# A change to a kernel

A Trainium2 kernel in raw Bass. Each change is traced through the code before it is run; then its result is given, and at the end why.

## The inputs

From the reference program:

~~~python
D_MODEL = 1024
BATCH = 1
SEQ = 256
DEPTH = 2
DEC_BATCH = 8
DEC_SEQ = 4
PAST_LEN = 1024
PAGE_SIZE = 128
N_MIXERS = 2
N_RET_LAYERS = (DEPTH + 1) // 2
N_MOBA_LAYERS = DEPTH // 2
RET_HEADS = 4
RET_DK = 256
RET_DV = 512
RET_CHUNK = 128
RET_QK = RET_HEADS * RET_DK
RET_V = RET_HEADS * RET_DV
MOBA_HEADS = 8
MOBA_DH = 128
MOBA_W = MOBA_HEADS * MOBA_DH
MOBA_BLOCK = 256
MOBA_TOPK = 3
MOBA_QBLK = 16
EPS = 1e-6
NEG = -1e30
kernel_name = "retnet_moba_hybrid_step"
_drawn_inputs = setup_inputs
def setup_inputs(seed: int = 0) -> dict:
    key = jax.random.key(seed)
    ks = jax.random.split(key, 20)
    n_pages = PAST_LEN // PAGE_SIZE
    used = DEC_BATCH * n_pages
    n_pool = used + max(1, used // 4)
    f32 = jnp.float32
    D = D_MODEL
    nrm = lambda k, shape, s: jax.random.normal(k, shape, f32) * s
    page_table = jax.random.permutation(ks[0], n_pool)[:used].reshape(DEC_BATCH, n_pages).astype(jnp.int32)
    return {
        "x_prompt": nrm(ks[1], (BATCH, SEQ, D), 1.0),
        "x_sample": nrm(ks[2], (DEC_BATCH, DEC_SEQ, D), 1.0),
        "c_prompt": nrm(ks[3], (BATCH, D), 1.0),
        "c_sample": nrm(ks[4], (DEC_BATCH, D), 1.0),
        "state_ret": nrm(ks[5], (N_RET_LAYERS, DEC_BATCH, RET_HEADS, RET_DK, RET_DV), 0.1),
        "cache_k": nrm(ks[6], (N_MOBA_LAYERS, n_pool, PAGE_SIZE, MOBA_HEADS, MOBA_DH), 1.0),
        "cache_v": nrm(ks[7], (N_MOBA_LAYERS, n_pool, PAGE_SIZE, MOBA_HEADS, MOBA_DH), 1.0),
        "page_table": page_table,
        "norm_g": 1.0 + nrm(ks[8], (DEPTH, D), 0.02),
        "w_ada": nrm(ks[9], (DEPTH, D, 3 * D), 0.5 * D ** -0.5),
        "b_ada": nrm(ks[10], (DEPTH, 3 * D), 0.02),
        "w_ret_in": nrm(ks[11], (N_RET_LAYERS, D, 2 * RET_QK + 2 * RET_V), D ** -0.5),
        "ret_gn_g": 1.0 + nrm(ks[12], (N_RET_LAYERS, RET_HEADS, RET_DV), 0.02),
        "w_ret_out": nrm(ks[13], (N_RET_LAYERS, RET_V, D), RET_V ** -0.5),
        "w_moba_in": nrm(ks[14], (N_MOBA_LAYERS, D, 4 * MOBA_W), D ** -0.5),
        "moba_q_g": 1.0 + nrm(ks[15], (N_MOBA_LAYERS, MOBA_DH), 0.02),
        "moba_k_g": 1.0 + nrm(ks[16], (N_MOBA_LAYERS, MOBA_DH), 0.02),
        "w_moba_out": nrm(ks[17], (N_MOBA_LAYERS, MOBA_W, D), MOBA_W ** -0.5),
    }
def setup_inputs(seed=0):
    import zlib
    import numpy as np
    out = dict(_drawn_inputs(seed))
    spreads = {}
    factors = {}
    for name, (base, spread) in spreads.items():
        noise = np.random.default_rng([zlib.crc32(name.encode()), seed]).standard_normal(out[name].shape)
        drawn = base * np.exp(spread * noise) if base else spread * noise
        out[name] = __import__('jax').numpy.asarray(drawn.astype(out[name].dtype))
    for name, factor in factors.items():
        out[name] = (out[name] * factor).astype(out[name].dtype)
    return out
~~~

## The kernel

This version passes the check below. Parts that the changes do not touch are left out, as marked.

~~~python
from contextlib import ExitStack
import numpy as np
import concourse.bass as bass
from concourse import mybir
F32 = mybir.dt.float32
F32R = mybir.dt.float32r
I32 = mybir.dt.int32
ALU = mybir.AluOpType
ACT = mybir.ActivationFunctionType
AX_X = mybir.AxisListType.X
P = 128
D = 1024
KT = D // P
CH = 512
NP = 256
NS = 8
TS = 4
ROWS = NP + NS * TS
RH, DK, DV = 4, 256, 512
MH, DH = 8, 128
# ... lines 21 to 38 left out
def const_table():
# ... lines 40 to 72 left out
    slope = 2.0 ** (-8.0 * (2 * g + h2 + 1.0) / MH)
    kpos = (np.arange(PAGES)[:, None] * P + np.arange(32)[None, :]).reshape(-1)
    put("alibi", -slope[:, None] * (PAST + q[:, None] - kpos[None, :] - 32 * ii[:, None]))
    s, key = np.arange(NS), np.arange(32)
    ok = ((ii[:, None, None] == 0) & (key[None, None, :] // TS == s[None, :, None])
          & (key[None, None, :] % TS <= q[:, None, None]))
# ... lines 79 to 85 stand in the diff
def stream_units():
    units = [("ada", 0, c) for c in ADA_FIRST]
    for h in range(RH):
        units += [("ret", h, 0), ("ret", h, 1), ("ret", h, 2)]
        units += [("ada",) + x for x in ADA_AT.get(h, ())]
        units += [("state", h, 0), ("state", h, 1)]
    units += [("rout", 0, 0), ("rout", 0, 1)] + [("ada", 1, c) for c in ADA_FIRST[:3]]
# ... lines 93 to 95 left out
    for s in range(NS):
        units += [("k", s, 0), ("k", s, 1)]
        if s == NS - 1:
            units.append(("mout", 0, 0))
        if s == 0:
            units.append(("moba", 6, 0))
        if s == 1:
            units.append(("v", 0, 1))
# ... lines 104 to 112 stand in the diff
        plan[label] = (bank, count[bank])
        count[bank] += 1
    def misc(label):
        use(label, 6 + turn["misc"] % 2)
        turn["misc"] += 1
    def pair(a, b):
        k = 2 * (turn["pair"] % 2)
        turn["pair"] += 1
        use(a, k)
        use(b, k + 1)
# ... lines 123 to 183 left out
    def prompt_values(h):
        use(("pP", h), 1)
        use(("pO", h), 2)
    def g_chunk(c, tiles):
        for n in tiles:
            if n == 0:
                use(("part", "moba", c), 4)
            use(("row", "moba", c, n), 3 * n)
            if n == 1:
                use(("row", "moba", c, 2), 5)
    use(("pS", 0), 0)
# ... lines 195 to 222 stand in the diff
        use(("row", "mout", c, 2), 5)
    return plan
def build(nc, t):
# ... lines 226 to 230 left out
    for n, (kind, a, b) in enumerate(units):
# ... lines 232 to 234 left out
    with ExitStack() as ctx:
# ... lines 236 to 242 left out
        X = sb("x_rows", [P, 3, D])
        mod_at = -(-nc.sbuf_base // 32) * 32
        mod = sb("modulation", [P, 3, 2, D])
        hT_at = -(-nc.sbuf_base // 32) * 32
        hT = sb("h_turned", [P, KT, ROWS])
        norm_b = sb("norm_gain", [P, D])
# ... lines 249 to 289 left out
        L1, end1 = place(spec1)
        h_rows = arena[:, 0:3 * D].rearrange("p (a b) -> p a b", a=3)
# ... lines 292 to 294 left out
        squares = arena[:, end1 - 9 * P:end1 - 9 * P + CH]
        gains = arena[:, end1 - 2 * DH:end1].rearrange("p (a b) -> p a b", a=2)
        GT = norm_b[:, 0:MH * 32].rearrange("p (a b) -> p a b", a=MH)
        oT = norm_b[:, 256:512].rearrange("p (a b) -> p a b", a=MH)
        py = [L1["py"], norm_b[:, 512:768].rearrange("p (a b) -> p a b", a=2)]
        kbT = norm_b[:, :].rearrange("p (a b) -> p a b", b=32)
# ... lines 301 to 309 stand in the diff
            v = consts[:, at:at + n]
            return v.rearrange(pattern, **kw) if pattern else v
        ident = const("ident")
        SUMSQ, ROOT, RSTD, MEANVAR, SD, RSD = 0, 3, 6, 10, 16, 19
# ... lines 314 to 316 left out
        PEN, BMAX, MAXB, BIAS, SUMS, DENS = 58, 62, 66, 68, 74, 80
# ... lines 318 to 339 left out
        w_last_in, y_out = sem("w_last_in"), sem("y_out")
# ... lines 341 to 343 left out
        bias_ready, P_ready, px_ready, pP_ready, pr_ready, py_ready = (
            sem(n) for n in ("bias_ready", "P_ready", "px_ready", "pP_ready", "pr_ready", "py_ready"))
        prompt_state_out, k_out, rows_out = sem("prompt_state_out"), sem("k_out"), sem("rows_out")
        def wait_full(eng, label):
            b, n = plan[label]
            eng.wait_ge(full[b], n + 1)
            return bank[b]
        def wait_read(eng, label):
            b, n = plan[label]
            eng.wait_ge(free[b], n + 1)
# ... lines 354 to 359 left out
        def read_out(ins, label):
            ins.then_inc(free[plan[label][0]], 1)
# ... lines 362 to 379 left out
        def _(sp):
            def released(n):
                kind, a, b = units[n]
                if kind == "ada":
                    wait_full(sp, ("part", "ada", a, b))
                elif kind == "ret":
                    wait_full(sp, ("row", "ret", a, b, 1))
                elif kind == "rout" and b == 0:
                    sp.wait_ge(half_used, a + 1)
                elif kind in ("rout", "moba"):
                    wait_full(sp, ("row", kind, a, 1))
                elif kind == "state":
                    for s in range(4 * b, 4 * b + 4):
                        sp.wait_ge(state_new, NS * a + s + 1)
                        sp.dma_start(t["state_sample"][0, s, a].rearrange("(k p) v -> p k v", p=P),
                                     state_slot(a, s)).then_inc(state_out[2 * a + b], 16)
                    sp.wait_ge(state_out[2 * a + b], 64)
                elif kind == "k":
                    sp.wait_ge(kt_ready, 8 * a + 4 * b + 4)
                elif kind == "v" and b == 0:
                    sp.wait_ge(v_half_used, a + 1)
                elif kind == "v":
                    wait_full(sp, ("PV", a))
            xs = t["x_sample"].rearrange("b s d -> (b s) d")
            first = sum(n for _, n in CONSTS_FIRST)
            sp.dma_start(consts[:, 0:first], t["consts"][:, 0:first]).then_inc(consts_in, 16)
            page = {}
            for n, (kind, a, b) in enumerate(units):
                if n == 1:
                    sp.wait_ge(pool_zeroed, 2)
                    sp.dma_start(c_rows[0:1, :], t["c_prompt"]).then_inc(c_in, 16)
                    sp.dma_start(c_rows[1:1 + NS, :], t["c_sample"]).then_inc(c_in, 16)
                    sp.dma_start(bias_ada[0:12, :], t["b_ada"].rearrange("l (c n) -> (l c) n", c=6)).then_inc(bias_in, 16)
                    sp.dma_start(norm_b[:, :], t["norm_g"][0:1, :].partition_broadcast(P)).then_inc(norm_in[0], 16)
                if n == len(ADA_FIRST):
                    sp.dma_start(consts[:, first:], t["consts"][:, first:]).then_inc(tables_in, 16)
                if n == 3:
# ... lines 417 to 422 stand in the diff
                w = slot.rearrange("p (k n) -> p k n", k=KT)
                if kind == "ada":
                    src = t["w_ada"][a].rearrange("(k p) n -> p k n", p=P)
                    sp.dma_start(w, src[:, :, b * CH:(b + 1) * CH]).then_inc(got, 16)
                elif kind == "ret":
                    src = t["w_ret_in"][0].rearrange("(k p) n -> p k n", p=P)
                    if b == 0:
                        sp.dma_start(w[:, :, 0:DK], src[:, :, a * DK:(a + 1) * DK]).then_inc(got, 16)
                        at = RH * DK + a * DK
                        sp.dma_start(w[:, :, DK:2 * DK], src[:, :, at:at + DK]).then_inc(got, 16)
                    else:
                        at = 2 * RH * DK + (b - 1) * RH * DV + a * DV
                        sp.dma_start(w, src[:, :, at:at + DV]).then_inc(got, 16)
# ... lines 436 to 439 left out
                elif kind == "rout":
                    src = t["w_ret_out"][0, b * D:(b + 1) * D].rearrange("(k p) n -> p k n", p=P)
                    sp.dma_start(w, src[:, :, a * CH:(a + 1) * CH]).then_inc(got, 16)
                elif kind in ("moba", "mout"):
                    src = t["w_moba_in" if kind == "moba" else "w_moba_out"][0].rearrange("(k p) n -> p k n", p=P)
                    sp.dma_start(w, src[:, :, a * CH:(a + 1) * CH]).then_inc(got, 16)
                elif kind == "k":
                    if a == 0 and b == 0:
                        sp.dma_start(ptab[:, :], t["page_table"].rearrange("(o b) n -> o (b n)", o=1)
                                     ).then_inc(pages_in, 16)
                        sp.wait_ge(pages_in, 16)
                    if b == 0:
                        page[a] = [sp.value_load(ptab[0:1, PAGES * a + j:PAGES * a + j + 1], min_val=0,
                                                 max_val=t["cache_k"].shape[1] - 1) for j in range(PAGES)]
                    for j in range(4):
                        src = t["cache_k"][0, bass.ds(page[a][4 * b + j], 1)].rearrange("o p h d -> (o p) (h d)")
                        sp.dma_start(slot[:, j * D:(j + 1) * D], src).then_inc(got, 16)
                elif kind == "v":
                    for j in range(4):
# ... lines 459 to 467 stand in the diff
                sp.wait_ge(x_done, 3 + n + 1)
                sp.dma_start(yp[n] if n < 2 else ys, X[:, n, :] if n < 2 else X[0:32, 2, :]).then_inc(y_out, 16)
            sp.wait_ge(y_out, 48)
        @block.tensor
        def _(pe):
# ... lines 473 to 480 left out
            def add_groups(tag):
                label = ("row",) + tag + (2,)
                o = open_bank(label)
                wait_read(pe, ("part",) + tag)
                sealed(pe.matmul(o[:, :], const("rep"), part[:, :], start=True, stop=True), label)
            def project(tag, xT, tiles, between=None, before_half=None):
                outs, halves = {}, len(tiles)
                for half in range(halves):
                    if half and before_half:
                        before_half()
                    w = wait_unit(pe, tiles[half]).rearrange("p (k n) -> p k n", k=KT)
                    ends = half == halves - 1
                    for n in (2, 0, 1):
# ... lines 494 to 497 left out
                        for k in range(KT):
                            kk = half * KT + k
                            if n == 2:
                                g = 32 * (k % 4)
                                last = pe.matmul(o[g:g + 32, :], xT[:, kk, NP:ROWS], w[:, k, :],
                                                 start=kk < 4, stop=ends and k >= 4)
                            else:
                                if between and half == 0:
                                    between(KT * n + k)
                                last = pe.matmul(o[:, :], xT[:, kk, n * P:(n + 1) * P], w[:, k, :],
# ... lines 508 to 510 left out
                        elif n == 1:
                            last.then_inc(half_used, 1)
                add_groups(tag)
            def project_parts(tag, unit, between=None):
# ... lines 515 to 520 left out
                for k in range(KT):
                    g = 32 * (k % 4)
                    last = pe.matmul(o[g:g + 32, :], hT[:, k, NP:ROWS], w[:, k, :], start=k < 4, stop=k >= 4)
                sealed(last, ("part",) + tag)
                o = [open_bank(("row",) + tag + (i,)) for i in range(2)]
                for k in range(KT + LOW_LAG):
# ... lines 527 to 535 left out
                    if k >= LOW_LAG:
                        kk = k - LOW_LAG
                        pe.wait_ge(low_ready[LOW_BY[unit]], KT * m + kk + 1)
                        for i in range(2):
                            last = pe.matmul(o[i][:, :], xs[0][i][:, kk, :], low[:, kk, :], start=False,
# ... lines 541 to 546 left out
            def ada(layer, chunks):
                for c in chunks:
# ... lines 549 to 554 left out
                    for k in range(KT):
                        g = 32 * (k % 4)
                        last = pe.matmul(o[g:g + 32, :], cT[:, k, :], w[:, k, :], start=0 < k < 4, stop=k >= 4)
# ... lines 558 to 563 left out
            def turn(label, srcs):
                o = open_bank(label)
                for i, src in enumerate(srcs):
                    last = pe.transpose(o[:, i * P:(i + 1) * P], src, ident)
# ... lines 568 to 603 left out
            for h in range(RH):
# ... lines 605 to 615 left out
                for n in range(3):
                    wait_read(pe, ("qkT", h, n))
                    m = P if n < 2 else 32
                    for j in range(2):
                        last = pe.matmul(o[:, n * P:n * P + m], qkT[:, n, 2 + j, :], qkT[:, n, j, 0:m],
# ... lines 621 to 631 left out
                for s in range(NS):
                    wait_unit(pe, ("state", h, s // 4))
                    old = state_slot(h, s)
                    for j in range(2):
                        n = 2 * s + j
                        g = 32 * (n % 4)
                        last = pe.matmul(o[g:g + 32, :], L0["qpad"][:, j, 32 * s:32 * s + 32], old[:, j, :],
# ... lines 639 to 644 left out
                for j in range(2):
                    wait_read(pe, ("S1", h, j))
                    last = pe.matmul(o[:, :], qkT[:, 1, j, :], L0["S1"][:, j, :], start=False, stop=j == 1)
# ... lines 648 to 680 left out
            kt = L1["kt"].rearrange("p (h j) n -> p h j n", h=MH)
            pts = L1["PTs"].rearrange("p w (g i m) -> p w g i m", g=4, i=4)
            def sample_scores(s):
# ... lines 684 to 688 left out
                for e in range(2):
                    for j in range(4):
                        for g in range(4):
                            last = pe.matmul(o[32 * g:32 * g + 32, 0:288], qs[:, g, j, e, :], kt[:, 2 * g + e, j, :],
                                             start=e == 0 and j == 0, stop=e == 1 and j == 3)
                sealed(last, ("QK", s))
            def sample_values(s):
                pe.wait_ge(P_ready, s + 1)
                o = open_bank(("PT", s))
                for j in range(2):
                    pe.transpose(o[:, j * P:(j + 1) * P], L1["xe"][:, j * P:(j + 1) * P], ident)
                pe.transpose(o[0:32, 2 * P:3 * P], L1["xe"][:, 2 * P:2 * P + 32], ident)
                sealed(pe.matmul(o[:, 3 * P:3 * P + 5], const("pick_den"), st(SUMS, 5), start=True, stop=True,
                                 skip_group_check=True), ("PT", s))
                o = open_bank(("PV", s))
                wait_read(pe, ("PT", s))
                for half in range(2):
                    vv = wait_unit(pe, ("v", s, half)).rearrange("p (i n) -> p i n", i=4)
                    for i in range(4):
                        for g in range(4):
                            last = pe.matmul(o[32 * g:32 * g + 8, 0:2 * DH], pts[:, half, g, i, :],
                                             vv[:, i, 2 * g * DH:2 * (g + 1) * DH], start=half == 0 and i == 0,
                                             stop=False)
                    if half == 0:
                        last.then_inc(v_half_used, 1)
                for g in range(4):
                    last = pe.matmul(o[32 * g:32 * g + 8, 0:2 * DH], pts[:, 2, g, 0, :],
                                     L1["v"][:, 2, 2 * g * DH:2 * (g + 1) * DH], start=False, stop=True)
                sealed(last, ("PV", s))
            def prompt_scores(h):
                o = open_bank(("pS", h))
                pe.matmul(o[:, 0:P], pqT[:, h, 0:P], pkT[:, h, 0:P], start=True, stop=True, skip_group_check=True)
                sealed(pe.matmul(o[:, P:3 * P], pqT[:, h, P:NP], pkT[:, h, :], start=True, stop=True,
                                 skip_group_check=True), ("pS", h))
            def prompt_values(h):
                pe.wait_ge(pP_ready, h + 1)
                turn(("pP", h), [L1["px"][:, j * P:(j + 1) * P] for j in range(3)])
                o = open_bank(("pO", h))
                wait_read(pe, ("pP", h))
                vh = [L1["v"][:, n, h * DH:(h + 1) * DH] for n in range(2)]
                pe.matmul(o[:, 0:DH], L1["pPT"][:, 0, :], vh[0], start=True, stop=True, skip_group_check=True)
                pe.matmul(o[:, DH:2 * DH], L1["pPT"][:, 1, :], vh[0], start=True, stop=False, skip_group_check=True)
                sealed(pe.matmul(o[:, DH:2 * DH], L1["pPT"][:, 2, :], vh[1], start=False, stop=True,
                                 skip_group_check=True), ("pO", h))
            def weights(tag):
                if tag == ("mout", 1):
# ... lines 735 to 745 stand in the diff
                o = open_bank(("part",) + tag)
                for k in range(KT):
                    g = 32 * (k % 4)
                    last = pe.matmul(o[g:g + 32, :], hT[:, k, NP:ROWS], w[:, k, :], start=k < 4, stop=k >= 4)
                sealed(last, ("part",) + tag)
            def head_turned(h):
                pe.wait_ge(py_ready, 2 * h + 2)
                turn(("pY", h), [py[h % 2][:, n, :] for n in range(2)])
            def sequence_turned(s):
                wait_read(pe, ("PV", s))
                turn(("OT", s), [L1["oc"]])
            def g_chunk(c, tiles):
                for n in tiles:
# ... lines 759 to 805 stand in the diff
            def copy_part(tag):
                o = wait_full(act, ("part",) + tag)
                if readers:
                    wait_full(act, readers[-1])
                read_out(nc.scalar.activation(part[:, :], o[:, :], ACT.Copy), ("part",) + tag)
                readers.append(("mod", tag[1], tag[2], 1) if tag[0] == "ada" else ("row",) + tag + (2,))
# ... lines 812 to 827 left out
            def high_weights(u, pairs):
                n, _ = split_at(u)
                w = wait_unit(act, u)
                for i in pairs:
# ... lines 832 to 837 left out
                    nc.scalar.activation(w_high[u[0] == "moba"][:, 2 * i:2 * i + 2, :].rearrange("p a b -> p (a b)"),
                                         w[:, 2 * i * CH:(2 * i + 2) * CH], ACT.Copy).then_inc(high_ready, 1)
            def turn_h(layer):
                for n in range(3):
                    for half in range(2):
# ... lines 843 to 845 left out
                        o = wait_full(act, ("hT", layer, n, half))
                        nc.scalar.activation(h_high[:, 4 * half:4 * half + 4, n * P:(n + 1) * P],
                                             o[:, :].rearrange("p (k m) -> p k m", k=4),
                                             ACT.Copy).then_inc(h_high_ready, 1)
# ... lines 850 to 921 left out
            for c in range(6):
# ... lines 923 to 935 left out
                for n in range(3):
                    label = ("row", "moba", c, n)
                    done = 3 * c + n
                    if c < 4:
# ... lines 940 to 942 left out
                        nc.scalar.activation(squares, o[:, :], ACT.Square).then_inc(sq_ready, 1)
                        act.wait_ge(ms_ready, done + 1)
                        nc.scalar.activation(st(MSD, 4), st(MS, 4), ACT.Sqrt, bias=const("eps"),
                                             scale=1.0 / DH).then_inc(msd_ready, 1)
# ... lines 947 to 956 left out
            def prompt_exps(h):
                act.wait_ge(px_ready, h + 1)
                nc.scalar.activation(px[:, 0:P], px[:, 0:P], ACT.Exp, bias=st(PNEG), accum_out=st(PSUM))
                nc.scalar.activation(px[:, P:3 * P], px[:, P:3 * P], ACT.Exp, bias=st(PNEG + 1),
                                     accum_out=st(PSUM + 1)).then_inc(pP_ready, 1)
            def prompt_turned(h):
                o = wait_full(act, ("pP", h))
                if h:
                    wait_full(act, ("pO", h - 1))
                read_out(nc.scalar.activation(L1["pPT"].rearrange("p a b -> p (a b)"), o[:, 0:3 * P], ACT.Copy),
                         ("pP", h))
            def prompt_rows(h):
                act.wait_ge(pr_ready, h + 1)
                o = wait_full(act, ("pO", h))
                if h >= 2:
                    wait_full(act, ("pY", h - 2))
                nc.scalar.activation(py[h % 2][:, 0, :], o[:, 0:DH], ACT.Copy, scale=st(PRS))
                read_out(nc.scalar.activation(py[h % 2][:, 1, :], o[:, DH:2 * DH], ACT.Copy, scale=st(PRS + 1)),
                         ("pO", h))
            def gate_values(c, tiles):
                act.wait_ge(h_joined, 2)
                for n in tiles:
                    if n == 0:
                        copy_part(("moba", c))
                    label = ("row", "moba", c, n)
                    o = wait_full(act, label)
# ... lines 983 to 989 stand in the diff
                    oT[:, :, TS * s:TS * s + TS].rearrange("p (g e) q -> p g e q", g=4),
                    o[:, 0:P].rearrange("p (g m) -> p g m", g=4)[:, :, 0:8].rearrange("p g (e q) -> p g e q", e=2),
                    ACT.Copy), ("OT", s))
            act.wait_ge(new_k_ready, 1)
            prompt_exps(0)
            gate_values(6, (0,))
# ... lines 996 to 1012 stand in the diff
                        src = x[:, 64 * b:64 * b + 64].rearrange("p (j m) -> p j m", j=2)
                        dst = xe[:, 0:2 * P].rearrange("p (a m b j) -> p a b j m", a=2, b=2, j=2)[:, b // 2, b % 2]
                    else:
                        src, dst = x[:, 2 * P:288], xe[:, 2 * P:288]
                    last = nc.scalar.activation(dst, src, ACT.Exp, bias=st(BIAS + b), accum_out=st(SUMS + b))
                last.then_inc(P_ready, 1)
                o = wait_full(act, ("PT", s))
                if s:
                    wait_read(act, ("PV", s - 1))
# ... lines 1022 to 1039 stand in the diff
        @block.gpsimd
        def _(pool):
            nc.gpsimd.memset(c_rows, 0.0).then_inc(pool_zeroed, 1)
            nc.gpsimd.memset(bias_ada[:, :], 0.0).then_inc(pool_zeroed, 1)
            wait_full(pool, ("mod", 0, ADA_FIRST[-1], 0))
            pool.dma_start(L0["gn"], t["ret_gn_g"].rearrange("o h v -> o (h v)").partition_broadcast(P)
                           ).then_inc(gn_in, 16)
            wait_read(pool, ("mod", 0, 3, 0))
            wait_read(pool, ("mod", 0, 3, 1))
            pool.dma_start(norm_b[:, :], t["norm_g"][1:2, :].partition_broadcast(P)).then_inc(norm_in[1], 16)
            y, G = L0["y"], L0["G"]
# ... lines 1051 to 1053 left out
            for h in range(RH):
# ... lines 1055 to 1059 left out
                nc.gpsimd.tensor_tensor(
                    kM[:, :, :], kmix[:, :].bitcast(F32).unsqueeze(1).broadcast_to([P, NS, DK]),
                    const("kmask_s").unsqueeze(2).broadcast_to([P, NS, DK]), ALU.mult).then_inc(kM_ready, 1)
                for n in range(3):
                    wait_read(pool, ("row", "ret", h, 2, n))
                    nc.gpsimd.tensor_tensor(G[:, n, :], G[:, n, :], L0["gn"][:, h * DV:(h + 1) * DV],
                                            ALU.mult).then_inc(gate_ready, 1)
                def gate_rows(n):
                    wait_read(pool, ("row", "o", h, n))
                    pool.wait_ge(gate_ready, 3 * h + n + 1)
                    nc.gpsimd.tensor_tensor(y[:, n, :], y[:, n, :], G[:, n, :], ALU.mult).then_inc(y_ready, 1)
# ... lines 1071 to 1081 left out
            nc.gpsimd.memset(L1["PTs"][:, 2, :], 0.0).then_inc(pool_zeroed, 1)
            for n in range(3):
                wait_full(pool, ("hT", 1, n, 1))
            nc.gpsimd.memset(L1["qd"], 0.0).then_inc(pool_zeroed, 1)
            pool.wait_ge(gains_in, 32)
            low_weights(pool, nc.gpsimd.tensor_tensor, ("moba", 0, 0))
            for c in range(5):
                low_weights(pool, nc.gpsimd.tensor_tensor, ("moba", c + 1, 0))
# ... lines 1090 to 1092 left out
                for n in range(3):
                    wait_read(pool, ("row", "moba", c, n))
                    r = row_qk[:, which, n, (c % 2) * CH:(c % 2 + 1) * CH].rearrange("p (h d) -> p h d", h=4)
                    nc.gpsimd.tensor_tensor(r, r, gains[:, which, :].unsqueeze(1).broadcast_to([P, 4, DH]),
                                            ALU.mult).then_inc(qk_rows, 1)
            pool.wait_ge(qb_ready, 1)
            pool.wait_ge(pool_zeroed, 4)
            qb = L1["qbT"].rearrange("p (g e j) m -> p g e j m", g=4, e=2)
# ... lines 1101 to 1107 stand in the diff
                            "p (g j e m) -> p g j e m", g=4, j=4, e=2)
                        at = 8 * i + TS * e
                        last = nc.gpsimd.tensor_copy(dst[:, :, :, e, at:at + TS],
                                                     qb[32 * i:32 * i + 32, :, e, :, TS * s:TS * s + TS])
                last.then_inc(qd_ready, 1)
            pool.wait_ge(low_ready["gpsimd"], KT * sum(e == "gpsimd" for e in LOW_BY.values()))
            pad_queries(0)
            pool.wait_ge(qd_ready, 1)
            for n in range(2):
                wait_full(pool, ("row", "moba", 5, n))
                ms = slice(n * P, (n + 1) * P)
# ... lines 1119 to 1124 stand in the diff
                    pool.wait_ge(qd_ready, s + 2)
                if s == 0:
                    vp = t["v_prompt"][0, 0].rearrange("(n p) h d -> n p (h d)", p=P)
                    for c in (4, 5):
                        for n in range(3):
                            wait_read(pool, ("row", "moba", c, n))
                    for n in range(2):
# ... lines 1132 to 1143 stand in the diff
            for i in range(2 * RH):
                pool.wait_ge(state_out[i], 64)
        @block.vector
        def _(dve):
# ... lines 1148 to 1152 left out
            for b in range(8):
                last = nc.vector.memset(bank[b][:, :], 0.0)
            last.then_inc(psum_zeroed, 1)
            def h_scaled(layer):
                dve.wait_ge(root, layer + 1)
                link(nc.vector.reciprocal(st(RSTD, 3), st(ROOT, 3)))
                for n in range(3):
                    last = nc.vector.scalar_tensor_tensor(h_rows[:, n, :], X[:, n, :], st(RSTD + n),
# ... lines 1161 to 1166 left out
            def modulation(layer, chunks):
                for c in chunks:
                    at = (c % 2) * CH
                    for n in range(2):
                        label = ("mod", layer, c, n)
                        o = wait_full(dve, label)
                        if c // 2 == 1:
                            dve.wait_ge(norm_in[layer], 16)
                            ins = nc.vector.scalar_tensor_tensor(mod[:, 0, n, at:at + CH], o[:, :], 1.0,
# ... lines 1176 to 1180 left out
            def turn_h(layer):
                for n in range(2):
                    for half in range(2):
                        label = ("hT", layer, n, half)
                        o = wait_full(dve, label)
                        dve.wait_ge(h_high_ready, 4 * layer + 2 * n + half + 1)
                        ks = slice(4 * half, 4 * half + 4)
                        read_out(nc.vector.tensor_tensor(h_low[layer][:, ks, n * P:(n + 1) * P],
# ... lines 1189 to 1204 stand in the diff
                o = wait_full(dve, label)
                read_out(nc.vector.tensor_copy(cT[:, 4 * half:4 * half + 4, :],
# ... lines 1207 to 1292 left out
            for c in range(6):
                for n in range(3):
# ... lines 1295 to 1297 left out
                    if c < 4:
# ... lines 1299 to 1304 left out
                        ins = nc.vector.scalar_tensor_tensor(dst, o[:, :].rearrange("p (h d) -> p h d", h=4),
# ... lines 1306 to 1317 left out
            def prompt_max(h):
                o = wait_full(dve, ("pS", h))
                if h:
                    wait_full(dve, ("pP", h - 1))
                read_out(nc.vector.scalar_tensor_tensor(px, const("dist_p"), -(2.0 ** (-8.0 * (h + 1) / MH)),
                                                        o[:, 0:3 * P], ALU.mult, ALU.add), ("pS", h))
                wait_read(dve, ("pS", h))
                nc.vector.tensor_reduce(st(PNEG), px[:, 0:P], AX_X, ALU.max, negate=True)
                nc.vector.tensor_reduce(st(PNEG + 1), px[:, P:3 * P], AX_X, ALU.max, negate=True).then_inc(px_ready, 1)
            def prompt_sums(h):
                dve.wait_ge(pP_ready, h + 1)
                if h:
                    wait_read(dve, ("pO", h - 1))
                nc.vector.reciprocal(st(PRS, 2), st(PSUM, 2)).then_inc(pr_ready, 1)
            px, x = L1["px"], L1["x"]
            wait_full(dve, ("pT", 1, 1, 1))
            wait_full(dve, ("row", "moba", 5, 1))
            dve.wait_ge(k_out, 48)
            kt = L1["kt"]
            nc.vector.tensor_copy(kt[:, :, 2 * P:2 * P + 32], kbT).then_inc(new_k_ready, 1)
            prompt_max(0)
            def output_rows(s):
# ... lines 1340 to 1346 left out
                read_out(nc.vector.scalar_tensor_tensor(L1["oc"], o[:, DH:2 * DH], st(PICK + 1), L1["oc"],
                                                        ALU.mult, ALU.add), ("PV", s))
            blocks = lambda a, n: a.rearrange("p (b m) -> p b m", b=n)
            for s in range(NS):
                if s:
                    wait_full(dve, ("QK", s - 1))
                for pg in range(PAGES):
                    if pg % 4 == 0:
# ... lines 1355 to 1366 stand in the diff
                nc.vector.tensor_reduce(soft[:, 4:8], blocks(o[:, 0:2 * P], 4), AX_X, ALU.add)
                nc.vector.tensor_tensor(x[:, 0:2 * P], o[:, 0:2 * P], const("alibi"), ALU.add)
                read_out(nc.vector.tensor_tensor(x[:, 2 * P:288], o[:, 2 * P:288],
                                                 const("alibi_new", "p (s m) -> p s m", s=NS)[:, s, :], ALU.add),
                         ("QK", s))
                wait_read(dve, ("QK", s))
# ... lines 1373 to 1385 left out
                link(nc.vector.scalar_tensor_tensor(st(TIE, 4), bsum, st(LOW), const("tie"), ALU.is_equal, ALU.mult))
                link(nc.vector.tensor_reduce(st(TOPT), st(TIE, 4), AX_X, ALU.max))
                link(nc.vector.tensor_scalar(st(PEN, 4), st(TIE, 4), st(TOPT), NEG, ALU.is_equal, ALU.mult))
                link(nc.vector.tensor_tensor(st(BMAX, 4), bmax, st(PEN, 4), ALU.add))
                link(nc.vector.tensor_reduce(st(MAXB), st(BMAX, 4), AX_X, ALU.max))
                if s:
# ... lines 1392 to 1408 stand in the diff
         ("state_sample", (1, NS, RH, DK, DV)), ("k_prompt", (1, 1, NP, MH, DH)), ("v_prompt", (1, 1, NP, MH, DH)),
         ("k_sample", (1, NS, TS, MH, DH)), ("v_sample", (1, NS, TS, MH, DH))]
# ... lines 1411 to 1424 left out
~~~

## The check

Each version is built for the chip and then run in the instruction-level simulator with its race detector on. The run must end, and the outputs must be finite and agree with the reference within bounds. A version can fail by a data race, a semaphore race, a deadlock, NaN or inf, wrong values, a read of memory that it has not written, or a refusal by the build. The simulator fills memory that was never written with NaN and refuses most reads of bytes that still belong to an earlier tile.

## Change 1, to the kernel above

~~~diff
--- before.py
+++ after.py
@@ -79,7 +79,12 @@
     put("alibi_new", np.where(ok, -slope[:, None, None] * (q[:, None, None] - key[None, None, :] % TS), NEG))
     return t.astype(np.float32)
 ADA_AT = {RH - 1: [(0, c) for c in ADA_GATE]}
-G_AFTER = 3
+HEAD_EARLY = (1, 2, 4, 6)
+HEAD_LATE = {1: 3, 2: 5, 3: 7}
+GATE_TILE = {0: (6, 1), 1: (7, 0), 2: (7, 1)}
+GATE_TURN = 3
+LAST_OUT_AT = 5
+OUT_TILES = {5: ((1, 0),), 6: ((1, 1),), 7: ((0, 0), (0, 1))}
 SPLIT = [("ret", h, b) for h in range(RH) for b in range(3)] + [("moba", c, 0) for c in range(6)]
 LOW_BY = {u: "vector" if u[0] == "ret" and u[2] else "gpsimd" for u in SPLIT}
 LOW_LAG = 2
@@ -104,9 +109,13 @@
         units.append(("v", s, 0))
         if s:
             units.append(("v", s, 1))
-        if s == G_AFTER:
+        if s == 0:
             units.append(("moba", 7, 0))
     return units
+def heads_to_turn(s):
+    if s == 0:
+        return (0,)
+    return HEAD_EARLY[s - 1:s] + ((HEAD_LATE[s - 1],) if s - 1 in HEAD_LATE else ())
 def bank_plan():
     plan, count, turn = {}, [0] * 8, {"pair": 0, "misc": 0}
     def use(label, bank):
@@ -195,28 +204,28 @@
     g_chunk(6, (0,))
     prompt_values(0)
     for s in range(NS):
-        if s + 1 < MH:
-            use(("pS", s + 1), 0)
-        if s == NS - 1:
-            use(("pY", s - 1), 3)
-            use(("pY", s), 3)
-            pair(("row", "mout", 0, 0), ("row", "mout", 0, 1))
+        if s - 1 in HEAD_LATE:
+            prompt_values(HEAD_LATE[s - 1])
+        if s < len(HEAD_EARLY):
+            use(("pS", HEAD_EARLY[s]), 0)
         use(("QK", s), 6)
-        if s == 0:
-            g_chunk(6, (1,))
+        if s in GATE_TILE:
+            g_chunk(GATE_TILE[s][0], GATE_TILE[s][1:])
+        if s == GATE_TURN:
+            use(("GT", 0), 4)
+            use(("GT", 1), 5)
+        for c, n in OUT_TILES.get(s, ()):
+            use(("row", "mout", c, n), 2 * (1 - c) + n)
         if s:
             use(("OT", s - 1), 5)
-        if s + 1 < MH:
-            prompt_values(s + 1)
-        if 0 < s < NS - 1:
-            use(("pY", s - 1), 3)
+        if s < len(HEAD_EARLY):
+            prompt_values(HEAD_EARLY[s])
+        for h in heads_to_turn(s):
+            use(("pY", h), 3)
         use(("PT", s), 4)
         use(("PV", s), 7)
-        if s == G_AFTER:
-            g_chunk(7, range(2))
-            use(("GT", 0), 4)
-            use(("GT", 1), 5)
-    pair(("row", "mout", 1, 0), ("row", "mout", 1, 1))
+        if s in HEAD_LATE:
+            use(("pS", HEAD_LATE[s]), 0)
     use(("OT", NS - 1), 5)
     for c in range(2):
         use(("part", "mout", c), 4)
@@ -301,9 +310,7 @@
         soft = cT[:, :, :].rearrange("p a b -> p (a b)")
         pqT = mod[:, 0, :, :].rearrange("p a b -> p (a b)").rearrange("p (h t) -> p h t", h=MH)
         pkT = mod[:, 1, :, :].rearrange("p a b -> p (a b)").rearrange("p (h t) -> p h t", h=MH)
-        w_last = L1["kt"].rearrange("p a b -> p (a b)")[:, 0:KT * CH].rearrange(
-            "p (k n) -> p k n", k=KT)
-        pyT = pqT
+        w_last = mod[:, 0:2, :, :].rearrange("p a b c -> p (a b c)").rearrange("p (k n) -> p k n", k=KT)
         bank = [ctx.enter_context(nc.psum_tensor(f"bank{b}", [P, CH], F32)) for b in range(8)]
         def const(name, pattern=None, **kw):
             at, n = cols[name]
@@ -417,6 +424,10 @@
                     sp.dma_start(X[:, 0:2, :], t["x_prompt"][0].rearrange("(n p) d -> p n d", p=P)).then_inc(x_in, 16)
                     for i in range(4):
                         sp.dma_start(X[32 * i:32 * i + 32, 2, :], xs).then_inc(x_in, 16)
+                if (kind, a, b) == ("k", LAST_OUT_AT, 0):
+                    wait_full(sp, ("pS", MH - 1))
+                    sp.dma_start(w_last, t["w_moba_out"][0].rearrange("(k p) n -> p k n", p=P)[:, :, CH:2 * CH]
+                                 ).then_inc(w_last_in, 16)
                 if n >= RING:
                     released(n - RING)
                 slot, got = ring[:, n % RING, :], landed[n % RING]
@@ -459,9 +470,6 @@
                         src = t["cache_v"][0, bass.ds(page[a][4 * b + j], 1)].rearrange(
                             "o (i p) h d -> (o p) i (h d)", p=32)
                         sp.dma_start(slot[j:P:4, :].rearrange("p (i n) -> p i n", i=4), src).then_inc(got, 16)
-            wait_full(sp, ("QK", NS - 1))
-            sp.dma_start(w_last, t["w_moba_out"][0].rearrange("(k p) n -> p k n", p=P)[:, :, CH:2 * CH]
-                         ).then_inc(w_last_in, 16)
             yp = t["y_prompt"][0].rearrange("(n p) d -> n p d", p=P)
             ys = t["y_sample"].rearrange("b s d -> (b s) d")
             for n in range(3):
@@ -735,11 +743,11 @@
                     pe.wait_ge(w_last_in, 16)
                     return w_last
                 return wait_unit(pe, tag + (0,)).rearrange("p (k n) -> p k n", k=KT)
-            def prompt_tile(tag, xT, n):
+            def prompt_tile(tag, x_of, n):
                 w = weights(tag)
                 o = open_bank(("row",) + tag + (n,))
                 for k in range(KT):
-                    last = pe.matmul(o[:, :], xT[:, k, n * P:(n + 1) * P], w[:, k, :], start=k == 0, stop=k == KT - 1)
+                    last = pe.matmul(o[:, :], x_of(k, n), w[:, k, :], start=k == 0, stop=k == KT - 1)
                 sealed(last, ("row",) + tag + (n,))
             def sample_tile(tag):
                 w = weights(tag)
@@ -759,47 +767,43 @@
                     if n == 0:
                         sample_tile(("moba", c))
                     pe.wait_ge(h_joined, n + 1)
-                    prompt_tile(("moba", c), hT, n)
+                    prompt_tile(("moba", c), lambda k, n: hT[:, k, n * P:(n + 1) * P], n)
                     if n == 1:
                         add_groups(("moba", c))
             prompt_scores(0)
             g_chunk(6, (0,))
             prompt_values(0)
             for s in range(NS):
-                if s + 1 < MH:
-                    prompt_scores(s + 1)
-                if s == NS - 1:
-                    for h in (s - 1, s):
-                        head_turned(h)
-                    for h in (s - 1, s):
-                        wait_read(pe, ("pY", h))
+                if s - 1 in HEAD_LATE:
+                    prompt_values(HEAD_LATE[s - 1])
+                if s < len(HEAD_EARLY):
+                    prompt_scores(HEAD_EARLY[s])
                 sample_scores(s)
-                if s == NS - 1:
-                    prompt_tile(("mout", 0), pyT, 0)
-                if s == 0:
-                    g_chunk(6, (1,))
-                if s:
-                    sequence_turned(s - 1)
-                if s + 1 < MH:
-                    prompt_values(s + 1)
-                if 0 < s < NS - 1:
-                    head_turned(s - 1)
-                sample_values(s)
-                if s == G_AFTER:
-                    g_chunk(7, range(2))
+                if s in GATE_TILE:
+                    g_chunk(GATE_TILE[s][0], GATE_TILE[s][1:])
+                if s == GATE_TURN:
                     for half in range(2):
                         wait_read(pe, ("row", "moba", 6 + half, 2))
                         turn(("GT", half), [L1["G"][:, 2, (4 * half + j) * P:(4 * half + j + 1) * P]
                                             for j in range(4)])
-            prompt_tile(("mout", 0), pyT, 1)
+                for c, n in OUT_TILES.get(s, ()):
+                    for h in HEAD_EARLY[-1:] + (MH - 1,):
+                        wait_read(pe, ("pY", h))
+                    prompt_tile(("mout", c), lambda k, n: L1["G"][:, n, k * P:(k + 1) * P], n)
+                if s:
+                    sequence_turned(s - 1)
+                if s < len(HEAD_EARLY):
+                    prompt_values(HEAD_EARLY[s])
+                for h in heads_to_turn(s):
+                    head_turned(h)
+                sample_values(s)
+                if s in HEAD_LATE:
+                    prompt_scores(HEAD_LATE[s])
             sequence_turned(NS - 1)
-            prompt_tile(("mout", 1), pyT, 0)
             pe.wait_ge(yTs_ready, 1)
-            sample_tile(("mout", 0))
-            prompt_tile(("mout", 1), pyT, 1)
-            add_groups(("mout", 0))
-            sample_tile(("mout", 1))
-            add_groups(("mout", 1))
+            for c in range(2):
+                sample_tile(("mout", c))
+                add_groups(("mout", c))
         @block.scalar
         def _(act):
             readers = []
@@ -983,7 +987,8 @@
                     read_out(nc.scalar.activation(L1["G"][:, n, (c - 6) * CH:(c - 5) * CH], o[:, :], ACT.Silu), label)
             def head_turned(h):
                 o = wait_full(act, ("pY", h))
-                read_out(nc.scalar.activation(pyT[:, h, :], o[:, 0:NP], ACT.Copy), ("pY", h))
+                read_out(nc.scalar.activation(L1["G"][:, 0:2, h * DH:(h + 1) * DH],
+                                              o[:, 0:NP].rearrange("p (n m) -> p n m", n=2), ACT.Copy), ("pY", h))
             def sequence_turned(s):
                 o = wait_full(act, ("OT", s))
                 read_out(nc.scalar.activation(
@@ -996,17 +1001,27 @@
             prompt_turned(0)
             prompt_rows(0)
             for s in range(NS):
-                if s + 1 < MH:
-                    prompt_exps(s + 1)
-                if s == NS - 1:
-                    head_turned(s - 1)
-                    head_turned(s)
+                if s - 1 in HEAD_LATE:
+                    prompt_turned(HEAD_LATE[s - 1])
+                    prompt_rows(HEAD_LATE[s - 1])
+                if s < len(HEAD_EARLY):
+                    prompt_exps(HEAD_EARLY[s])
+                if s in GATE_TILE:
+                    c, n = GATE_TILE[s]
+                    gate_values(c, (n,) if n == 0 else (n, 2))
+                if s == GATE_TURN:
+                    for half in range(2):
+                        label = ("GT", half)
+                        o = wait_full(act, label)
+                        read_out(nc.scalar.activation(GT[:, 4 * half:4 * half + 4, :],
+                                                      o[:, :].rearrange("p (k m) -> p k m", k=4)[:, :, 0:32],
+                                                      ACT.Copy), label)
                 if s:
                     sequence_turned(s - 1)
-                if s + 1 < MH:
-                    prompt_turned(s + 1)
-                if 0 < s < NS - 1:
-                    head_turned(s - 1)
+                if s < len(HEAD_EARLY):
+                    prompt_turned(HEAD_EARLY[s])
+                for h in heads_to_turn(s):
+                    head_turned(h)
                 act.wait_ge(bias_ready, s + 1)
                 for b in range(5):
                     if b < 4:
@@ -1022,18 +1037,10 @@
                 nc.scalar.activation(L1["PTs"][:, 0:2, :].rearrange("p a b -> p (a b)"), o[:, 0:2 * P], ACT.Copy)
                 nc.scalar.activation(st(DENS, 5), o[:, 3 * P:3 * P + 5], ACT.Copy, accum_out=st(DEN))
                 read_out(nc.scalar.activation(L1["PTs"][0:32, 2, :], o[0:32, 2 * P:3 * P], ACT.Copy), ("PT", s))
-                if s == 0:
-                    gate_values(6, (1, 2))
-                if s + 1 < MH:
-                    prompt_rows(s + 1)
-                if s == G_AFTER:
-                    gate_values(7, range(3))
-                    for half in range(2):
-                        label = ("GT", half)
-                        o = wait_full(act, label)
-                        read_out(nc.scalar.activation(GT[:, 4 * half:4 * half + 4, :],
-                                                      o[:, :].rearrange("p (k m) -> p k m", k=4)[:, :, 0:32],
-                                                      ACT.Copy), label)
+                if s < len(HEAD_EARLY):
+                    prompt_rows(HEAD_EARLY[s])
+                if s in HEAD_LATE:
+                    prompt_exps(HEAD_LATE[s])
             sequence_turned(NS - 1)
             copy_part(("mout", 0))
             copy_part(("mout", 1))
@@ -1101,7 +1108,6 @@
             def pad_queries(s):
                 if s >= 2:
                     wait_full(pool, ("QK", s - 2))
-                    pool.wait_ge(py_ready, 2 * (s - 1))
                 for i in range(4):
                     for e in range(2):
                         dst = L1["qd"][32 * i:32 * i + 32, s % 2, :].rearrange(
@@ -1119,6 +1125,7 @@
                 nc.gpsimd.tensor_tensor(hT[:, :, ms], h_high[:, :, ms].bitcast(F32), h_low[1][:, :, ms].bitcast(F32),
                                         ALU.add).then_inc(h_joined, 1)
             pool.wait_ge(h_joined, 2)
+            gated = 0
             for s in range(NS):
                 if s + 1 < NS:
                     pad_queries(s + 1)
@@ -1132,12 +1139,20 @@
                         pool.dma_start(vp[n], L1["v"][:, n, :]).then_inc(rows_out, 16)
                     pool.dma_start(t["v_sample"][0].rearrange("b s h d -> (b s) (h d)"), L1["v"][0:32, 2, :]
                                    ).then_inc(rows_out, 16)
-                h = s
-                wait_read(pool, ("pO", h))
-                for n in range(2):
-                    wait_read(pool, ("row", "moba", 6 + h // 4, n))
-                    nc.gpsimd.tensor_tensor(py[h % 2][:, n, :], py[h % 2][:, n, :],
-                                            L1["G"][:, n, h * DH:(h + 1) * DH], ALU.mult).then_inc(py_ready, 1)
+                heads = (0,) if s == 0 else ()
+                if s - 1 in HEAD_LATE:
+                    heads += (HEAD_LATE[s - 1],)
+                if s < len(HEAD_EARLY):
+                    heads += (HEAD_EARLY[s],)
+                for h in heads:
+                    wait_read(pool, ("pO", h))
+                    for n in range(2):
+                        wait_read(pool, ("row", "moba", 6 + h // 4, n))
+                        nc.gpsimd.tensor_tensor(py[h % 2][:, n, :], py[h % 2][:, n, :],
+                                                L1["G"][:, n, h * DH:(h + 1) * DH], ALU.mult).then_inc(py_ready, 1)
+                gated += len(heads)
+                if heads:
+                    pool.wait_ge(py_ready, 2 * gated)
             pool.wait_ge(rows_out, 48)
             pool.wait_ge(k_out, 48)
             pool.wait_ge(prompt_state_out, 16 * RH)
@@ -1189,16 +1204,16 @@
                                                          o[:, :].rearrange("p (k m) -> p k m", k=4),
                                                          h_high[:, ks, n * P:(n + 1) * P].bitcast(F32),
                                                          ALU.subtract), label)
-            def add_to_x(tag, c, tiles=range(3)):
+            def add_to_x(tag, c, tiles=range(3), ends=1):
                 cs = slice(c * CH, (c + 1) * CH)
                 for n in tiles:
                     label = ("row",) + tag + (n,)
                     o = wait_full(dve, label)
-                    tmp = h_rows[:, n, cs]
+                    tmp = h_rows[:, n, cs] if tag[0] == "rout" else squares
                     read_out(nc.vector.tensor_tensor(tmp, o[:, :], mod[:, 2, n // 2, cs], ALU.mult), label)
                     wait_read(dve, label)
                     ins = nc.vector.tensor_tensor(X[:, n, cs], X[:, n, cs], tmp, ALU.add)
-                    if c == 1:
+                    if c == ends:
                         ins.then_inc(x_done, 1)
             for half in range(2):
                 label = ("cT", half)
@@ -1355,12 +1370,14 @@
                         slot = wait_unit(dve, ("k", s, pg // 4))
                     page = slot[:, (pg % 4) * D:(pg % 4 + 1) * D].rearrange("p (b m) -> p b m", m=32)
                     nc.vector.transpose(kt[:, :, 32 * pg:32 * pg + 32], page).then_inc(kt_ready, 1)
+                    if pg == 3 and s - 1 in HEAD_LATE:
+                        prompt_sums(HEAD_LATE[s - 1])
                 if s == 0:
                     prompt_sums(0)
                 if s:
                     output_rows(s - 1)
-                if s + 1 < MH:
-                    prompt_max(s + 1)
+                if s < len(HEAD_EARLY):
+                    prompt_max(HEAD_EARLY[s])
                 o = wait_full(dve, ("QK", s))
                 if s:
                     wait_full(dve, ("PT", s - 1))
@@ -1392,17 +1409,18 @@
                     dve.wait_ge(P_ready, s)
                 link(nc.vector.tensor_scalar(st(BIAS + 4), st(MAXB), new_max, -1.0, ALU.max, ALU.mult))
                 nc.vector.tensor_scalar(st(BIAS, 4), st(PEN, 4), st(BIAS + 4), None, ALU.add).then_inc(bias_ready, 1)
-                if s + 1 < MH:
-                    prompt_sums(s + 1)
-            add_to_x(("mout", 0), 0, (0,))
+                if s < len(HEAD_EARLY):
+                    prompt_sums(HEAD_EARLY[s])
+                if s in HEAD_LATE:
+                    prompt_max(HEAD_LATE[s])
+                for c, n in OUT_TILES.get(s, ()):
+                    add_to_x(("mout", c), c, (n,), 0)
             output_rows(NS - 1)
-            add_to_x(("mout", 0), 0, (1,))
             wait_read(dve, ("OT", NS - 1))
             wait_read(dve, ("GT", 1))
             nc.vector.tensor_tensor(hT[:, :, NP:ROWS], oT, GT, ALU.mult).then_inc(yTs_ready, 1)
-            add_to_x(("mout", 1), 1, (0, 1))
-            add_to_x(("mout", 0), 0, (2,))
-            add_to_x(("mout", 1), 1, (2,))
+            for c in range(2):
+                add_to_x(("mout", c), c, (2,), 1)
 _INS = ["x_prompt", "x_sample", "c_prompt", "c_sample", "state_ret", "cache_k", "cache_v", "page_table", "norm_g",
         "w_ada", "b_ada", "w_ret_in", "ret_gn_g", "w_ret_out", "w_moba_in", "moba_q_g", "moba_k_g", "w_moba_out"]
 _OUTS = [("y_prompt", (1, NP, D)), ("y_sample", (NS, TS, D)), ("state_prompt", (1, 1, RH, DK, DV)),
~~~

### Trace

1. The hunks in order.
- Constants: `G_AFTER` goes; `HEAD_EARLY`, `HEAD_LATE`, `GATE_TILE`, `GATE_TURN`, `LAST_OUT_AT` and `OUT_TILES` arrive.
- `stream_units`: `("moba", 7, 0)` moves from after `v(3,1)` to after `v(0,0)`. `heads_to_turn` is new.
- `bank_plan`: new order; mout tiles sit in banks `2*(1-c)+n`.
- `w_last` moves from `kt` to `mod[:, 0:2]`; `pyT` goes.
- SP: the `w_last` DMA now precedes unit `k(5,0)`, after `("pS", 7)`.
- PE: `prompt_tile` takes `x_of`; the sequence loop is reordered, and mout prompt tiles run at s = 5, 6, 7.
- ACT: `head_turned` writes `L1["G"][:, 0:2]`; the loop is reordered.
- Pool: `pad_queries` loses its `py_ready` wait; gating follows the head lists and ends in `py_ready >= 2*gated`.
- DVE: `add_to_x` gets `ends` and uses `squares` as its temporary; sums and maxima move.

2. Head order. PE runs values for 0 before the loop, 1 at s=0, 2 at s=1, 3 and 4 at s=2, 5 and 6 at s=3, and 7 at s=4. `heads_to_turn` gives (0), (1), (2,3), (4,5), (6,7), then empty; at s=5 the slice `HEAD_EARLY[4:5]` is empty and 4 is not in `HEAD_LATE`. Every head is turned once and in order, so the threshold `2*h+2` on `py_ready` matches Pool's order (0,1), (2), (3,4), (5,6), (7).

3. Does `py[h % 2]` survive its reuse? ACT's s=2 opens with `prompt_turned(3)`, then `prompt_rows(3)`, which waits for `("pY", 1)`, turned at s=1. `prompt_rows(4)` waits for `("pY", 2)`, which PE turns at s=2 before `sample_values(2)`. `prompt_rows(7)` at s=4 needs `("pY", 5)`, turned at s=3. The line `wait_full(act, ("pY", h - 2))` holds in each case.

4. Is `G` overwritten too early? ACT writes columns of head h after `("pY", h)` is full. PE turned it after `py_ready >= 2*h+2`, so Pool has finished reading those columns. The `GT` turns read only `G[:, 2]`. As lhsT, `G[:, n, k*P:(k+1)*P]` is head k transposed, 128 by 128, which is the same mathematics as `pyT`. PE waits for the reads of `pY` 6 and 7 before the first output tile.

5. `w_last` is 2*2*1024 = 4096 floats, equal to KT*CH. It covers `pqT` and `pkT`, whose last printed reader is `prompt_scores(7)`, and SP waits for `("pS", MH - 1)`. `mod[:, 2]` stays for `add_to_x`. This closes.

6. The stream, counted from `k(0,0)` as position 0:
- 0 k00, 1 k01, 2 moba6, 3 v00, 4 moba7
- 5 k10, 6 k11, 7 v01, 8 v10, 9 v11
- 10 k20, 11 k21, 12 v20, 13 v21

SP loads in this order, and before unit n it runs `released(n - RING)`. For moba7 that is `wait_full(sp, ("row", "moba", 7, 1))`. When does PE finish that tile? `GATE_TILE[2]` is `(7, 1)`, so it comes at s=2, after `sample_scores(2)`. PE's program order before it contains `sample_values(0)` (units 3 and 7), `sample_values(1)` (units 8 and 9) and `sample_scores(2)`, which depends on DVE's transposes of units 10 and 11.

7. Can SP reach unit 11 without the release of unit 4? Loading position 4+RING waits for that release, so positions up to 11 need RING >= 8. The value of `RING` is in a left-out part, so its bound must come from space.
- A slot holds 4*D = 4096 floats, 16384 bytes per partition.
- `x_rows` takes 12288 bytes, `modulation` 24576, `h_turned` 8*288*4 = 9216, `norm_gain` 4096; together 50176.
- `kt` is 8*4*288 floats = 36864 bytes; `G` and `v` need three rows of 1024 floats each, 12288 bytes apiece; together 61440.

All of these are live in the sequence loop. The Trainium skill's SBUF page gives about 208 KiB usable per partition, which is 212992 bytes. The remainder is about 101,200 bytes, so at most 6 slots even before constants, queries and `x`. RING >= 8 would need 131072 bytes. It is impossible.

8. The cycle, run by possible sizes.
- RING 6: unit 10, `k(2,0)`, waits for moba7's release. DVE at s=2 stands at `wait_unit(dve, ("k", s, pg // 4))`, so `kt_ready` does not move. PE's wait inside `sample_scores` is left out, but its result depends on those transposes. PE never reaches `g_chunk(7, (1,))`.
- RING 5: unit 9, `v(1,1)`, waits for it. PE is in `sample_values(1)` at `wait_unit(pe, ("v", s, half))` with half = 1, before tile (7,1).
- RING 4: unit 8, `v(1,0)`, is the blocked one, with the same result.
- RING 3: unit 7, `v(0,1)`, already blocks `sample_values(0)`.

In each case SP waits for a PE result that PE issues only after data SP has not loaded.

9. Could another engine break the cycle? The only increment that satisfies SP is the seal of `("row", "moba", 7, 1)` on `full[3]` (bank 3n for n=1). Could a different label on bank 3 pass the count instead? Bank 3 also carries `pY`, but the threshold is the tile's own position in the plan, of the `pY` labels behind 0 and 1 only, and PE's increments are in plan order. At s=2 the plan puts `(7, 1)` before the `pY` of heads 2 and 3. Nothing earlier can fill the count.

10. Was this closed in the earlier order? moba7 stood after `v(3,1)`, and both tiles were computed directly after `sample_values(3)`, before any later unit was needed. moba6 is still harmless: its tile 1 follows `sample_scores(0)`, which needs only positions 0 and 1.

11. Remaining places. Tiles 0 and 1 get chunk 1 at s=5 and 6 and chunk 0 at s=7, so `ends=0` raises `x_done` once per tile when both halves are in; the sample tile uses `ends=1`. SP's thresholds 4, 5 and 6 fit. `squares` as a temporary has its last printed other use in ACT's `c < 4` chunks; its overlap with other L1 buffers cannot be judged from the printed lines. Pool's removed wait is replaced by `py_ready >= 2*gated`. Neither adds a failure that comes sooner.

12. Weighing: the head order, `G` reuse and `w_last` placement are sound. The early moba7 unit holds a ring slot from s=0 until s=2 while units needed before its release queue behind it. This holds on every schedule for any ring that fits, so the expected first failure is a hang in sequence 1 or 2.

Verdict before the run: it deadlocks (chance of passing: 4 in 100).

### Result

The version deadlocked.

~~~text
DeadlockException: Deadlock detected!
simulate(): machine quiescent with 44 timeline(s) still parked — deadlock:
  core 0 I-3822: parked on SemWait { wait: SyncWait { sync_type: semaphore, id: 102, ant_name: Some("landed2"), wait_mode: sem_ge_imm, wait_value: Some(368), wait_reg: None }, receive_overhead_ns: 29 }
  core 0 I-490: parked on SemWait { wait: SyncWait { sync_type: semaphore, id: 107, ant_name: Some("bank_full3"), wait_mode: sem_ge_imm, wait_value: Some(22), wait_reg: None }, receive_overhead_ns: 0 }
  core 0 I-5206: parked on SemWait { wait: SyncWait { sync_type: semaphore, id: 176, ant_name: Some("px_ready"), wait_mode: sem_ge_imm, wait_value: Some(4), wait_reg: None }, receive_overhead_ns: 8 }
[cut]
~~~

## Trying a fix

Step 8 found this fault: SP's wait on `bank_full3` for 22 is likely unit `("moba", 7, 0)`'s release, and the `landed2` wait likely PE's for its ring-blocked value unit. The message is cut. Its `px_ready` 4 fits ACT in `prompt_exps(3)`. The unit must enter the stream later.

~~~diff
--- before.py
+++ after.py
@@ -110,5 +110,5 @@
         if s:
             units.append(("v", s, 1))
-        if s == 0:
+        if s == 1:
             units.append(("moba", 7, 0))
     return units
~~~

Counted from `k(0,0)` as 0, the unit moves to position 9, behind `v(1,1)`; `k(2,0)` and `k(2,1)` take 10 and 11. A ring of three or more loads both before needing its release, and loading it needs nothing after tile (7,0). The count of units is unchanged. The main risk is a second fault hidden so far: `squares` as temporary from s = 5 may overlap live arena buffers whose layout is left out. Chance of passing: 77 in 100.

The patched version failed with a data race.

~~~text
RaceCondition: Single-core race (core 0)
WRITE(arena) without proper synchronization with prior op READ(arena) which is DVE instruction #637, but this WRITE is only synchronized with DVE instructions through #636.
Prior Instruction I-7145 : DVE TensorTensor wait:S[bank_read2]>=27 out=[dt.float32@x_rows_set:[[3072, 128], [1, 512]]] in=[dt.float32@x_rows_set:[[3072, 128], [1, 512]], dt.float32@arena_set+19392:[[20544, 128], [1, 512]]] op=AluOpType.add  update:S[x_done]++1
Current Instruction I-7147 : DVE TensorTensor wait:S[bank_full3]>=29 out=[dt.float32@arena_set+19392:[[20544, 128], [1, 512]]] in=[dt.float32@bank3_set:[[512, 128], [1, 512]], dt.float32@modulation_set+4096:[[6144, 128], [1, 512]]] op=AluOpType.mult  update:S[bank_read3]++1
~~~

### A second try, on top of the first

The deadlock is gone; a race that it hid now shows. I-7145, the add of tile (0, 0) at s = 7, reads the temporary at `arena_set+19392`, namely `squares`. I-7147, the multiply of tile (0, 1), rewrites those 512 columns after waiting only for `bank_full3` 29, which does not order it behind DVE instruction #637. The change replaced each tile's own `h_rows` columns with this one buffer. The two sample tiles repeat the slip: chunk 0's add has no increment, and chunk 1's bank opens after the multiply's read alone. Each output add must therefore finish before the next multiply. `h_rows` might overlay live data, so waits are preferred: `x_done` reaches 4 + n where both halves are in, and the other adds can take `link`, whose definition is left out but which likely increments and waits.

~~~diff
--- before.py
+++ after.py
@@ -1216,4 +1216,8 @@
                     if c == ends:
                         ins.then_inc(x_done, 1)
+                        if tag[0] == "mout":
+                            dve.wait_ge(x_done, 4 + n)
+                    elif tag[0] == "mout":
+                        link(ins)
             for half in range(2):
                 label = ("cT", half)
~~~

Three `rout` tiles leave `x_done` at 3, and output tiles 0, 1 and 2 raise it to 4, 5 and 6, so each wait counts its own add and cannot hang. Chunk 1 of the prompt tiles and chunk 0 of the sample tile take `link`. The remaining risks are its hidden definition and an overlap of `squares` with live data, which the run up to s = 7 makes less likely. Chance of passing: 86 in 100.

The patched version passed the check.

The run confirms both patches together; the patched version was not run on a chip. They cure the hang and the reuse race. The second patch waits more often than the race asks. The first patch's run reported nothing at the multiplies of tiles (1, 1) and (0, 0), so the waits already there ordered them behind the chunk 1 adds. The multiply of sample chunk 0 is ordered behind tile (0, 1)'s add through `yTs_ready` and PE, and the wait after the last sample add guards no later multiply. By the printed code the waits needed are the one after tile (0, 0) and the `link` after chunk 0 of the sample tile. The patch guesses that `link` waits, since its definition is left out, and no run tested the `link` branch alone.

## Why change 1 failed

A ring filled and released in order may not place a unit so early that its release needs data at least one ring length behind it. The rule comes from the code: in-order engines and a bounded ring. Earlier, `("moba", 7, 0)` followed `v(3,1)`, and both its tiles ran directly after `sample_values(3)`, before any later unit was needed. A chip would hang too; the Trainium skill's page on debugging hangs names unsatisfiable semaphore waits as a cause.

The second rule: a temporary shared by DVE instructions may be rewritten only after a wait or an explicit drain that covers its last read. Before the change `h_rows[:, n, cs]` gave each tile and chunk its own columns, so no such wait was needed.

The trace in hindsight. The forecast of a hang was right. Steps 6 to 8 decided it: the unit positions, the release by tile (7,1), and the space bound on the ring. Step 12's "sequence 1 or 2" left out the ring of 3, which step 8 had rightly stopped in `sample_values(0)`; the run stopped in sequence 1.

`RING` is left out, so step 8 ran several sizes. The first message narrows it: a ring of 6 would let `prompt_max(3)` finish, and a ring of 3 would stop PE in sequence 0, so 4 or 5 remains.

Step 11 asked whether `squares` overlaps other L1 buffers, but not whether one output tile may rewrite it while the add before it still reads it. The hang hid that race, and the run of the first patch showed it. The patched version passed with the single buffer and added waits.

To carry over. When a unit is moved earlier in an in-order ring stream, find the event that releases its slot and check that everything the consumer needs before that event lies less than one ring length behind the unit. If the ring length is not printed, bound it by the space left in SBUF. When separate temporaries become one, find the wait or explicit drain that orders each rewrite after the last read, on the same engine too.
